# A change to a kernel

A Trainium2 kernel in Tile. Each change is traced through the code before it is run; then its result is given, and at the end why.

## The inputs

From the reference program:

~~~python
D_MODEL = 1024
BATCH = 1
SEQ = 512
DEPTH = 1
SSD_EXPAND = 2
D_INNER = SSD_EXPAND * D_MODEL
SSD_HEAD_DIM = 64
SSD_HEADS = D_INNER // SSD_HEAD_DIM
SSD_GROUPS = 4
SSD_HEADS_PER_GROUP = SSD_HEADS // SSD_GROUPS
D_STATE = 128
D_CONV = 5
SSD_CHUNK = 128
CONV_DIM = D_INNER + 2 * SSD_GROUPS * D_STATE
NORM_EPS = 1e-5
ATTN_HEAD_DIM = 64
DIL_PATTERNS = ((128, 1), (512, 4), (2048, 16))
N_PATTERNS = len(DIL_PATTERNS)
HEADS_PER_PATTERN = 4
ATTN_HEADS = N_PATTERNS * HEADS_PER_PATTERN
ATTN_WIDTH = ATTN_HEADS * ATTN_HEAD_DIM
ATTN_OUT_WIDTH = HEADS_PER_PATTERN * ATTN_HEAD_DIM
D_FF = 4 * D_MODEL
N_BRANCHES = 2
IN_SPLITS = (D_INNER, CONV_DIM, SSD_HEADS, SSD_HEADS, ATTN_WIDTH, ATTN_WIDTH, ATTN_WIDTH, N_BRANCHES * D_MODEL)
IN_COLS = sum(IN_SPLITS)
kernel_name = "hybrid_ssd_dilated_attn_gated_deepnorm"
_drawn_inputs = setup_inputs
def setup_inputs(seed: int = 0) -> dict:
    key = jax.random.key(seed)
    ks = jax.random.split(key, 24)
    beta = (8.0 * DEPTH) ** -0.25
    nrm = lambda k, shape: jax.random.normal(k, shape, dtype=jnp.float32)
    def dt_bias(k):
        dt = jnp.exp(jax.random.uniform(k, (SSD_HEADS,), minval=math.log(1e-3), maxval=math.log(1e-1)))
        return dt + jnp.log(-jnp.expm1(-dt))
    return {
        "x": nrm(ks[0], (BATCH, SEQ, D_MODEL)),
        "w_in": nrm(ks[1], (D_MODEL, IN_COLS)) * D_MODEL ** -0.5,
        "b_gate": 0.02 * nrm(ks[2], (N_BRANCHES * D_MODEL,)),
        "conv_w": nrm(ks[3], (D_CONV, CONV_DIM)) * D_CONV ** -0.5,
        "conv_b": 0.02 * nrm(ks[4], (CONV_DIM,)),
        "dt_bias_f": dt_bias(ks[5]),
        "dt_bias_b": dt_bias(ks[6]),
        "a_log_f": jnp.log(jax.random.uniform(ks[7], (SSD_HEADS,), minval=1.0, maxval=16.0)),
        "a_log_b": jnp.log(jax.random.uniform(ks[8], (SSD_HEADS,), minval=1.0, maxval=16.0)),
        "d_skip": 1.0 + 0.1 * nrm(ks[9], (SSD_HEADS,)),
        "ssd_norm_w": 1.0 + 0.1 * nrm(ks[10], (D_INNER,)),
        "w_proj_ssd": nrm(ks[11], (D_INNER, D_MODEL)) * D_INNER ** -0.5 * beta,
        "w_proj_attn": nrm(ks[12], (ATTN_OUT_WIDTH, D_MODEL)) * ATTN_OUT_WIDTH ** -0.5 * beta,
        "w_out": nrm(ks[13], (D_MODEL, D_MODEL)) * D_MODEL ** -0.5 * beta,
        "ln1_g": 1.0 + 0.1 * nrm(ks[14], (D_MODEL,)),
        "ln1_b": 0.02 * nrm(ks[15], (D_MODEL,)),
        "w_up": nrm(ks[16], (D_MODEL, D_FF)) * D_MODEL ** -0.5 * beta,
        "w_down": nrm(ks[17], (D_FF, D_MODEL)) * D_FF ** -0.5 * beta,
        "ln2_g": 1.0 + 0.1 * nrm(ks[18], (D_MODEL,)),
        "ln2_b": 0.02 * nrm(ks[19], (D_MODEL,)),
    }
def setup_inputs(seed=0):
    import zlib
    import numpy as np
    out = dict(_drawn_inputs(seed))
    spreads = {}
    factors = {'b_gate': 8.0,
     'conv_b': 8.0,
     'd_skip': 6.31,
     'ssd_norm_w': 3.61,
     'ln1_b': 2.86,
     'ln2_b': 2.859}
    for name, (base, spread) in spreads.items():
        noise = np.random.default_rng([zlib.crc32(name.encode()), seed]).standard_normal(out[name].shape)
        drawn = base * np.exp(spread * noise) if base else spread * noise
        out[name] = __import__('jax').numpy.asarray(drawn.astype(out[name].dtype))
    for name, factor in factors.items():
        out[name] = (out[name] * factor).astype(out[name].dtype)
    return out
~~~

## The kernel

This version passes the check below.

~~~python
import math
from contextlib import ExitStack
import numpy as np
import concourse.bass as bass
import concourse.tile as tile
from concourse import mybir
from concourse._compat import with_exitstack
F32 = mybir.dt.float32
F32R = mybir.dt.float32r
AF = mybir.ActivationFunctionType
ALU = mybir.AluOpType
AX = mybir.AxisListType
P = 128
S = 512
D = 1024
KT = D // P
NCH = S // P
HEADS = 32
GROUPS = 4
HD = 64
EPS = 1e-5
ALPHA = 2.0 ** 0.25
NEG = -1e30
NU, ND = 4, 4
QT = 1.36
CS = 3
WARM = 11
PRIO = 100
TAIL = 4
QT = 1.36
QUOTA = [4, 4, 5, 15]
V_CW, V_CB, V_BG, V_DSK, V_NW = 0, 120, 144, 160, 176
def f32(ap):
    return ap.bitcast(F32)
@with_exitstack
def hybrid_layer_kernel(ctx: ExitStack, tc: tile.TileContext, t: dict, out: bass.AP):
    nc = tc.nc
    act, dve, pool, pe, dma = nc.scalar, nc.vector, nc.gpsimd, nc.tensor, nc.sync
    const = ctx.enter_context(tc.tile_pool(name="const", bufs=1))
    wp = ctx.enter_context(tc.tile_pool(name="wp", bufs=2))
    dram = ctx.enter_context(tc.tile_pool(name="dram", bufs=1, space=bass.MemoryType.DRAM))
    tri = const.tile([P, 6, P], F32, name="tri")
    vec = const.tile([P, 192], F32, name="vec")
    dtv = const.tile([P, P], F32, name="dtv")
    epsv = const.tile([P, 32], F32, name="epsv")
    pool.memset(epsv[:, 0:1], 4.0 * EPS)
    pool.memset(epsv[:, 1:2], EPS)
    ident, t_le, t_ge, t_gt, t_lt, ones = (tri[:, i, :] for i in range(6))
    dr_acr = dram.tile([64, S], F32, name="dr_acr")
    dr_ear = dram.tile([64, S], F32, name="dr_ear")
    dr_qk = dram.tile([12, P, S], F32, name="dr_qk")
    dr_v = dram.tile([S, 768], F32, name="dr_v")
    dr_gate = dram.tile([16, P, S], F32, name="dr_gate")
    dr_st = dram.tile([S, 8], F32, name="dr_st")
    dr_w0 = dram.tile([S, 4], F32, name="dr_w0")
    fillers = [("q", j) for j in range(6)] + [("k", j) for j in range(6)] + [("g", j) for j in range(16)]
    def col_tile(kind, j):
        base = {"z": 0, "x": 16, "B": 32, "C": 36, "q": 40, "k": 46, "g": 52}[kind]
        return t["w_in"][base + j]
    class Stream:
        def __init__(self):
            self.srcs, self.raw, self.hl, self.n = [], {}, {}, 0
        def add(self, ap, width=1024, hold=None):
            self.srcs.append((ap, width, hold))
        def load(self, i):
            if i < len(self.srcs) and i not in self.raw:
                ap, width, hold = self.srcs[i]
                r = wp.tile([P, 1024], F32, name=f"wraw{i}", tag="wraw", bufs=3)
                dma.dma_start(r[:, :width], ap)
                self.raw[i] = r
        def prep(self, i):
            if i < len(self.srcs) and i not in self.hl:
                self.load(i)
                ap, width, hold = self.srcs[i]
                if hold and hold[0] not in held:
                    return
                r = self.raw[i]
                if hold:
                    h = held[hold[0]].tile([P, 1024], F32R, name=f"wh{i}", tag=f"h{hold[1]}", bufs=1)
                    l = held[hold[0]].tile([P, 1024], F32R, name=f"wl{i}", tag=f"l{hold[1]}", bufs=1)
                else:
                    h = wp.tile([P, 1024], F32R, name=f"wh{i}", tag="wh", bufs=2)
                    l = wp.tile([P, 1024], F32R, name=f"wl{i}", tag="wl", bufs=2)
                with tc.high_priority(PRIO):
                    act.copy(h[:, :width], r[:, :width])
                    dve.tensor_sub(l[:, :width], r[:, :width], f32(h[:, :width]))
                self.hl[i] = (h, l)
        def get(self, ahead=1):
            i = self.n
            self.n += 1
            self.prep(i)
            for j in range(i, i + 4):
                self.load(j)
            for j in range(i + 1, i + 1 + ahead):
                self.prep(j)
            return self.hl.pop(i)
    held = {}
    ws = Stream()
    def mm3(ps, ls, rs, first=True, last=True):
        n = len(ls)
        for i, ((lh, ll), (rh, rl)) in enumerate(zip(ls, rs)):
            pe.matmul(ps, lh, rh, start=(first and i == 0), stop=False)
            pe.matmul(ps, lh, rl, start=False, stop=False)
            ins = pe.matmul(ps, ll, rh, start=False, stop=(last and i == n - 1))
        return ins
    edge = ctx.enter_context(tc.tile_pool(name="edge", bufs=1, side="right"))
    edge.tile([P, 56], F32, name="edge")
    yp_ctx = ExitStack()
    yp = yp_ctx.enter_context(tc.tile_pool(name="yp", bufs=1, side="right"))
    ys = [yp.tile([P, S], F32, name=f"y{j}", tag="y", bufs=17) for j in range(16)]
    ps_ctx = ExitStack()
    psp = ps_ctx.enter_context(tc.tile_pool(name="psp", bufs=2, space=bass.MemoryType.PSUM))
    def ps_tile(tag, name, bufs):
        return psp.tile([P, 512], F32, name=name, tag=tag, bufs=bufs)
    pa = ExitStack()
    xp = pa.enter_context(tc.tile_pool(name="xp", bufs=1))
    sp = pa.enter_context(tc.tile_pool(name="sp", bufs=2))
    plan0 = [("B", 0), ("C", 0)] + [("x", j) for j in range(4)]
    mix = []
    nf = 0
    for g in range(GROUPS):
        conv = [] if g == 3 else [("B", g + 1), ("C", g + 1)] + [("x", 4 * g + 4 + j) for j in range(4)]
        light = [] if g else [("z", j) for j in range(4)]
        nz = [] if g == 3 else [("z", 4 * g + 4 + j) for j in range(4)]
        fl = fillers[nf:nf + QUOTA[g]]
        nf += QUOTA[g]
        while nz or fl:
            light += fl[:1] + nz[:1]
            fl, nz = fl[1:], nz[1:]
        seq, na, nb = [], len(light), len(conv)
        while light or conv:
            if light and (not conv or (na - len(light)) * (nb + 1) <= (nb - len(conv) + 1) * (na - 1)):
                seq.append(light.pop(0))
            else:
                seq.append(conv.pop(0))
        mix.append(seq)
    for k in range(KT):
        ws.add(t["w_vd"][k], 832)
    for k, j in plan0 + mix[0] + mix[1] + mix[2] + mix[3]:
        ws.add(col_tile(k, j))
    xh = [xp.tile([P, S], F32R, name=f"xh{k}") for k in range(KT)]
    xl = [xp.tile([P, S], F32R, name=f"xl{k}") for k in range(KT)]
    xs_hl = list(zip(xh, xl))
    warm = sp.tile([P, S], mybir.dt.bfloat16, name="warm", tag="sq", bufs=2)
    dve.memset(warm, 0.0)
    ps_w = ps_tile("tp", "ps_warm", 3)
    for _ in range(WARM):
        pe.matmul(ps_w, warm[:, :P], warm, start=True, stop=True)
    xr = []
    for k in range(KT):
        xr.append(sp.tile([P, S], F32, name=f"xr{k}", tag="x", bufs=8))
        dma.dma_start(xr[k], t["xT"][:, k, :])
        if k < 3:
            ws.load(k)
    dma.dma_start(vec, t["vec"])
    dma.dma_start(dtv, t["dtv"].to_broadcast([P, P]))
    dma.dma_start(tri, t["tri"])
    def split_x(k):
        if k < KT:
            with tc.high_priority(PRIO):
                act.copy(xh[k], xr[k])
                dve.tensor_sub(xl[k], xr[k], f32(xh[k]))
    dve.tensor_scalar(vec[:, V_CW:V_DSK], vec[:, V_CW:V_DSK], 0.5, None, op0=ALU.mult)
    tok = const.tile([P, NCH, P], F32, name="tok")
    acr = const.tile([P, NCH, 64], F32, name="acr")
    wdec = const.tile([P, NCH, 64], F32, name="wdec")
    etot = const.tile([P, NCH, 64], F32, name="etot")
    def v_dt_stage():
        pv = [ps_tile("mm", f"ps_va{i}", 3) for i in range(3)] + [ps_tile("tp", "ps_va3", 3)]
        pd = [ps_tile("tp", f"ps_vb{i}", 3) for i in range(2)] + [ps_tile("y", f"ps_vb{i}", 2) for i in (2, 3)]
        split_x(0)
        ws.prep(0)
        split_x(1)
        for k in range(KT):
            wh, wl = ws.get()
            split_x(k + 2)
            for i in range(NCH):
                xk = [(xh[k][:, i * P:(i + 1) * P], xl[k][:, i * P:(i + 1) * P])]
                mm3(pv[i], xk, [(wh[:, :512], wl[:, :512])], k == 0, k == KT - 1)
                mm3(pd[i][:, :320], xk, [(wh[:, 512:832], wl[:, 512:832])], k == 0, k == KT - 1)
        na = sp.tile([P, 64], F32, name="na", tag="acc", bufs=2)
        act.activation(na, dtv[:, 64:128], AF.Exp)
        dve.tensor_scalar(na, na, -1.0, None, op0=ALU.mult)
        tl = lambda n: sp.tile([P, NCH, 64], F32, name="dt" + n, tag=n, bufs={"G1": 4, "U": 2, "sq": 2}.get(n, 1))
        xb, e, w1, d1 = tl("G1"), tl("G2"), tl("U"), tl("sq")
        for i in range(NCH):
            dve.tensor_add(xb[:, i, :], pd[i][:, 256:320], dtv[:, 0:64])
            vs = sp.tile([P, 2, S], F32, name=f"vs{i}", tag="bc", bufs=2).rearrange("p a s -> p (a s)")
            act.copy(vs[:, 512:768], pd[i][:, 0:256])
            act.copy(vs[:, 0:512], pv[i])
            dma.dma_start(dr_v[i * P:(i + 1) * P, :], vs[:, :768])
        act.activation(e, xb, AF.Abs)
        act.activation(e, e, AF.Exp, scale=-1.0)
        dve.tensor_scalar(w1, e, 1.0, None, op0=ALU.add)
        dve.scalar_tensor_tensor(e, w1, -1.0, e, op0=ALU.add, op1=ALU.subtract)
        act.activation(w1, w1, AF.Ln)
        act.activation(d1, w1, AF.Exp, scale=-1.0)
        dve.tensor_mul(e, e, d1)
        dve.tensor_sub(w1, w1, e)
        dve.scalar_tensor_tensor(tok[:, :, 0:64], xb, 0.0, w1, op0=ALU.max, op1=ALU.add)
        dve.tensor_mul(tok[:, :, 64:128], tok[:, :, 0:64], na.unsqueeze(1).to_broadcast([P, NCH, 64]))
    def cumsum_stage():
        pc = ps_tile("tp", "ps_cum", 3)
        p4 = pc.rearrange("p (a c m) -> p a c m", a=2, c=NCH)
        af, ab = tok[:, :, 64:96], tok[:, :, 96:128]
        pe.matmul(p4[:, 0, :, 0:32], t_le, af, start=True, stop=True)
        pe.matmul(p4[:, 0, :, 32:64], t_ge, ab, start=True, stop=True)
        pe.matmul(p4[:, 1, :, 0:32], t_gt, af, start=True, stop=True)
        pe.matmul(p4[:, 1, :, 32:64], t_lt, ab, start=True, stop=True)
        act.copy(acr, p4[:, 0])
        act.activation(wdec, p4[:, 1], AF.Exp)
        dve.tensor_mul(wdec, wdec, tok[:, :, 0:64])
        pq = ps_tile("tp", "ps_tot", 3)
        pe.matmul(pq[:, :256].rearrange("p (c m) -> p c m", c=NCH), ones, tok[:, :, 64:128], start=True, stop=True)
        act.activation(etot.rearrange("p c m -> p (c m)"), pq[:, :256], AF.Exp)
        pr = ps_tile("tp", "ps_row", 3)
        for c in range(NCH):
            pe.transpose(pr[:64, c * P:(c + 1) * P], acr[:, c, :], ident)
        dve.tensor_scalar(acr[:, :, 32:64], acr[:, :, 32:64], -1.0, None, op0=ALU.mult)
        rows = sp.tile([64, S], F32, name="rows", tag="xw", bufs=1)
        act.copy(rows, pr[:64, :])
        dma.dma_start(dr_acr, rows)
        erows = sp.tile([64, S], F32, name="erows", tag="xwh", bufs=2)
        act.activation(erows, pr[:64, :], AF.Exp)
        dma.dma_start(dr_ear, erows)
    fm = {}
    def conv_silu(ps, ci, dst):
        w = lambda k: vec[:, V_CW + ci * 5 + k:V_CW + ci * 5 + k + 1]
        acc = sp.tile([P, S], F32, name=f"acc{ci}", tag="acc", bufs=2)
        act.activation(acc, ps, AF.Identity, bias=vec[:, V_CB + ci:V_CB + ci + 1], scale=w(2))
        for k, (o0, o1, i0, i1) in ((0, (2, S, 0, S - 2)), (1, (1, S, 0, S - 1)), (3, (0, S - 1, 1, S)), (4, (0, S - 2, 2, S))):
            dve.scalar_tensor_tensor(acc[:, o0:o1], ps[:, i0:i1], w(k), acc[:, o0:o1], op0=ALU.mult, op1=ALU.add)
        act.activation(dst, acc, AF.Tanh)
        dve.scalar_tensor_tensor(dst, dst, 1.0, acc, op0=ALU.add, op1=ALU.mult)
    def tile_task(kind, j):
        wh, wl = ws.get()
        ps = ps_tile("mm", f"ps_{kind}{j}", 3)
        for k in range(0, KT, 2):
            last_mm[0] = mm3(ps, [(wh[:, q * P:(q + 1) * P], wl[:, q * P:(q + 1) * P]) for q in (k, k + 1)], xs_hl[k:k + 2], k == 0, k == KT - 2)
            if k < KT - 2:
                yield QT
        evict(kind, j, ps)
        yield QT
    def evict(kind, j, ps):
        if kind == "x":
            dst = sp.tile([P, S], F32, name=f"x{j}", tag="x", bufs=8)
            conv_silu(ps, j, dst)
            fm["x", j] = dst
        elif kind in "BC":
            dst = sp.tile([P, S], F32, name=f"{kind}{j}", tag=kind, bufs=2)
            conv_silu(ps, (16 if kind == "B" else 20) + j, dst)
            fm[kind, j] = dst
        elif kind == "z":
            th = ys[j]
            act.activation(th, ps, AF.Tanh, scale=0.5)
            dve.scalar_tensor_tensor(th, th, 1.0, ps, op0=ALU.add, op1=ALU.mult)
        elif kind == "g":
            st = xp.tile([P, S], F32, name=f"g{j}", tag="stage", bufs=2)
            act.activation(st, ps, AF.Tanh, scale=0.5, bias=vec[:, V_BG + j:V_BG + j + 1])
            dma.dma_start(dr_gate[j], st)
        else:
            st = xp.tile([P, S], F32, name=f"{kind}{j}", tag="stage", bufs=2)
            sc = 0.125 if kind == "q" else 1.0
            if j < 2:
                act.activation(st, ps, AF.Copy, scale=sc)
            else:
                act.activation(st.rearrange("p (r i) -> p i r", r=4), ps.rearrange("p (i r) -> p i r", r=4), AF.Copy, scale=sc)
            dma.dma_start(dr_qk[{"q": 0, "k": 6}[kind] + j], st)
    last_mm = [None]
    def bg(seq):
        for k, j in seq:
            yield from tile_task(k, j)
    ch = lambda c: slice(c * P, (c + 1) * P)
    h3 = lambda ap: ap.rearrange("p (h d) -> p h d", h=8)
    tail = {}
    def norm(g):
        sq = tail[g]
        ps = ps_tile("tp", f"ps_ms{g}", 3)
        for c in range(NCH):
            pe.matmul(ps[:, c:c + 1], sq[:, ch(c)], ones[:, 0:1], start=True, stop=True)
        rr = sp.tile([P, NCH], F32, name=f"rr{g}", tag="rr", bufs=1)
        act.activation(rr, ps[:, 0:NCH], AF.Sqrt, bias=epsv[:, 0:1], scale=1.0 / 512.0)
        dve.reciprocal(rr, rr)
        yield 6.0
        ps = ps_tile("tp", f"ps_rr{g}", 3)
        for c in range(NCH):
            pe.matmul(ps[:, ch(c)], rr[:, c:c + 1].to_broadcast([P, P]), ident, start=True, stop=True)
        for j in range(4 * g, 4 * g + 4):
            dve.scalar_tensor_tensor(ys[j], ys[j], vec[:, V_NW + j:V_NW + j + 1], ps, op0=ALU.mult, op1=ALU.mult)
    def y_out(g, pr, xt, ms, be, sqs):
        j = 4 * g + pr
        py = ps_tile("y", f"ps_y{j}", 2)
        for c in range(NCH):
            for hh in range(2):
                hs = slice((pr * 2 + hh) * HD, (pr * 2 + hh + 1) * HD)
                pe.matmul(py[hh * HD:(hh + 1) * HD, ch(c)], xt[c][:, hs], ms[hh][:, ch(c)], start=True, stop=True)
        yt = sp.tile([P, S], F32, name=f"yt{j}", tag="acc", bufs=2)
        dve.scalar_tensor_tensor(yt, fm["x", j], vec[:, V_DSK + j:V_DSK + j + 1], py, op0=ALU.mult, op1=ALU.add)
        pool.tensor_add(yt, yt, be[:, 0, :])
        dve.tensor_mul(ys[j], ys[j], yt)
        sq = sp.tile([P, S], F32, name=f"sq{j}", tag="sq", bufs=2)
        act.activation(sq, ys[j], AF.Square)
        if pr:
            pool.tensor_add(sq, sq, sqs[-1])
        sqs.append(sq)
        tail[g] = sq
    late = [None]
    def ssd(g):
        xs = [fm["x", 4 * g + j] for j in range(4)]
        B, C = fm["B", g], fm["C", g]
        ps = ps_tile("tp", f"ps_bt{g}", 3)
        for c in range(NCH):
            pe.transpose(ps[:, ch(c)], B[:, ch(c)], ident)
        bth = sp.tile([P, S], F32R, name=f"bth{g}", tag="bth", bufs=1)
        btl = sp.tile([P, S], F32R, name=f"btl{g}", tag="btl", bufs=1)
        act.copy(bth, ps)
        dve.tensor_sub(btl, ps, f32(bth))
        ps = ps_tile("tp", f"ps_cb{g}", 3)
        for c in range(NCH):
            pe.matmul(ps[:, ch(c)], B[:, ch(c)], C[:, ch(c)], start=True, stop=True)
        cb = []
        for i, m in enumerate((t_le, t_ge)):
            cbm = sp.tile([P, NCH, P], F32, name=f"cb{i}_{g}", tag=f"cb{i}", bufs=1)
            dve.tensor_mul(cbm, ps.rearrange("p (c l) -> p c l", c=NCH), m.unsqueeze(1).to_broadcast([P, NCH, P]))
            cb.append(cbm)
        yield 3.0 if g else 10.0
        if late[0]:
            y_out(*late[0])
        yield 1.5
        xt = []
        for c in range(NCH):
            ps = ps_tile("tp", f"ps_xt{g}_{c}", 3)
            for j in range(4):
                pe.transpose(ps[:, ch(j)], xs[j][:, ch(c)], ident)
            xtok = sp.tile([P, S], F32, name=f"xt{g}_{c}", tag="xt", bufs=4)
            act.copy(xtok, ps)
            xt.append(xtok)
            yield 1.0
        bc = lambda ap: ap.unsqueeze(2).to_broadcast([P, 8, HD])
        prev = {}
        nrm = norm(g - 1) if g else iter(())
        steps = [(i, d, i if d == 0 else 3 - i) for i in range(3) for d in range(2)]
        xws = []
        def weigh(i, d, c):
            hs = slice(d * 32 + g * 8, d * 32 + g * 8 + 8)
            xw = sp.tile([P, S], F32, name=f"xw{g}_{d}_{c}", tag="xw", bufs=1)
            dve.tensor_mul(h3(xw), h3(xt[c]), bc(wdec[:, c, hs]))
            xwh = sp.tile([P, S], F32R, name=f"xwh{g}_{d}_{c}", tag="xwh", bufs=2)
            xwl = sp.tile([P, S], F32R, name=f"xwl{g}_{d}_{c}", tag="xwl", bufs=2)
            ins = act.copy(xwh, xw)
            dve.tensor_sub(xwl, xw, f32(xwh))
            xws.append((xwh, xwl))
            return ins
        weigh(*steps[0])
        for n, (i, d, c) in enumerate(steps):
            hs = slice(d * 32 + g * 8, d * 32 + g * 8 + 8)
            if n < 5:
                ins = weigh(*steps[n + 1])
            yield 3.0
            ps = ps_tile("tp", f"ps_st{g}_{d}_{c}", 3)
            mm3(ps, [(bth[:, ch(c)], btl[:, ch(c)])], [xws[n]])
            nx = c + 1 if d == 0 else c - 1
            pv = sp.tile([P, S], F32, name=f"pv{g}_{d}_{nx}", tag="pv", bufs=6)
            if i == 0:
                act.copy(pv, ps)
            else:
                pool.tensor_mul(h3(pv), h3(prev[d, c]), bc(etot[:, c, hs]))
                dve.tensor_add(pv, pv, ps)
            prev[d, nx] = pv
            if n in (2, 5):
                next(nrm, None)
        yield 2.0
        def head(pr, hh, bcs):
            h = g * 8 + pr * 2 + hh
            U = sp.tile([P, S], F32, name=f"U{h}", tag="U", bufs=2)
            G1 = sp.tile([P, S], F32, name=f"G1_{h}", tag="G1", bufs=4)
            G2 = sp.tile([P, S], F32, name=f"G2_{h}", tag="G2", bufs=1)
            for c in range(NCH):
                act.activation(U[:, ch(c)], bcs[1][:, hh, ch(c)], AF.Identity, bias=acr[:, c, 32 + h:33 + h])
            for c in range(NCH):
                dve.scalar_tensor_tensor(U[:, ch(c)], bcs[0][:, hh, ch(c)], acr[:, c, h:h + 1], U[:, ch(c)], op0=ALU.subtract, op1=ALU.min)
            act.activation(U, U, AF.Exp)
            for c in range(NCH):
                act.activation(G1[:, ch(c)], cb[0][:, c, :], AF.Copy, scale=tok[:, c, h:h + 1])
                act.activation(G2[:, ch(c)], cb[1][:, c, :], AF.Copy, scale=tok[:, c, 32 + h:33 + h])
            dve.tensor_add(G1, G1, G2)
            dve.tensor_mul(G1, G1, U)
            return G1
        sqs = []
        pend = None
        for pr in range(4):
            h0 = g * 8 + pr * 2
            j = 4 * g + pr
            bcs = []
            for d in range(2):
                b2 = sp.tile([P, 2, S], F32, name=f"bc{g}_{pr}_{d}", tag="bc", bufs=2)
                dma.dma_start(b2, dr_acr[d * 32 + h0:d * 32 + h0 + 2, :].rearrange("(o h) s -> o h s", o=1).to_broadcast([P, 2, S]))
                bcs.append(b2)
            be = sp.tile([P, 2, S], F32, name=f"be{g}_{pr}", tag="be", bufs=2)
            for hh in range(2):
                dma.dma_start(be[hh * HD:(hh + 1) * HD], dr_ear.rearrange("(d h) s -> h d s", d=2)[h0 + hh:h0 + hh + 1].to_broadcast([HD, 2, S]))
            po = [ps_tile("tp", f"ps_yo{j}_{d}", 3) for d in range(2)]
            for d in range(2):
                for c in range(1 - d, NCH - d):
                    pe.matmul(po[d][:, ch(c)], prev[d, c][:, pr * P:(pr + 1) * P], C[:, ch(c)], start=True, stop=True)
            dve.tensor_mul(be[:, 0, P:], be[:, 0, P:], po[0][:, P:])
            dve.tensor_mul(be[:, 0, :P], be[:, 1, :P], po[1][:, :P])
            dve.tensor_mul(be[:, 1, P:S - P], be[:, 1, P:S - P], po[1][:, P:S - P])
            pool.tensor_add(be[:, 0, P:S - P], be[:, 0, P:S - P], be[:, 1, P:S - P])
            ms = []
            with tc.issue_after(ins.ins):
                ms.append(head(pr, 0, bcs))
            yield 7.0
            if pend:
                y_out(*pend)
            ms.append(head(pr, 1, bcs))
            yield 7.0
            pend = (g, pr, xt, ms, be, sqs)
        late[0] = pend
    def run(a, b, ta, tb):
        ua = ub = 0.0
        a, b = iter(a), iter(b)
        la = lb = True
        while la or lb:
            if la and (not lb or ua / ta <= ub / tb):
                try:
                    ua += next(a)
                except StopIteration:
                    la = False
            else:
                try:
                    ub += next(b)
                except StopIteration:
                    lb = False
    v_dt_stage()
    for n, _ in enumerate(bg(plan0)):
        if n == 4 * CS + 3:
            with tc.issue_after(last_mm[0].ins):
                cumsum_stage()
    with tc.manual_schedule(engines={mybir.EngineType.PE}):
        for g in range(GROUPS):
            rest = len(mix[g]) - (TAIL if g == 3 else 0)
            run(ssd(g), bg(mix[g][:rest]), 86.5 if g else 93.5, 4 * QT * rest)
        y_out(*late[0])
        for n, (k, j) in enumerate(mix[3][rest:]):
            for _ in tile_task(k, j):
                pass
            if n == 0:
                nrm = norm(3)
            if n in (1, 2):
                next(nrm, None)
    pa.close()
    a_order = [(d, i) for i in range(2) for d in range(3)] + [(d, i) for d in range(3, 8) for i in range(2)]
    for n, (d, i) in enumerate(a_order):
        if n == 12:
            for q in range(2):
                ws.add(t["w_pa"][q], hold=("wb", q))
        ws.add(t["w_ps"][d, i])
    for k in range(4):
        ws.add(t["w_out"][k])
        ws.add(t["w_out"][4 + k], hold=("wo", k))
        ws.add(t["w_up"][k], hold=("wu", k))
    mp = ExitStack()
    mx = mp.enter_context(tc.tile_pool(name="mx", bufs=1, reuse_waits="tile"))
    mixa = [mx.tile([P, S], F32, name=f"mixa{d}", tag="mix", bufs=9) for d in range(8)]
    mixl = []
    ath = [mx.tile([P, S], F32R, name=f"ath{i}") for i in range(2)]
    atl = [mx.tile([P, S], F32R, name=f"atl{i}") for i in range(2)]
    yhp = yp_ctx.enter_context(tc.tile_pool(name="yhp", bufs=1, side="right", reuse_waits="tile"))
    gp = yp_ctx.enter_context(tc.tile_pool(name="gp", bufs=2, side="right", reuse_waits="tile"))
    yh = [yhp.tile([P, S], F32R, name=f"yh{j}") for j in range(16)]
    yl = []
    for j in range(16):
        yl.append(yp.tile([P, S], F32R, name=f"yl{j}", tag="y", bufs=17))
        act.copy(yh[j], ys[j])
        dve.tensor_sub(yl[j], ys[j], f32(yh[j]))
    y_hl = list(zip(yh, yl))
    at_ctx = ExitStack()
    ap = at_ctx.enter_context(tc.tile_pool(name="ap", bufs=1, reuse_waits="tile"))
    def attention():
        vc = ap.tile([P, 4, 512], F32, name="vc")
        acs = [ap.tile([P, S], F32, name=f"ac{i}", tag="vf", bufs=2) for i in range(2)]
        v0 = ap.tile([P, 5, 256], F32, name="v0")
        qk = {}
        def load_qk(n):
            qk[n] = [ap.tile([P, S], F32, name=f"{x}{n}", tag=x, bufs=2) for x in "qk"]
            dma.dma_start(qk[n][0], dr_qk[n])
            dma.dma_start(qk[n][1], dr_qk[6 + n])
        load_qk(0)
        b0 = ap.tile([P, 4, 256], F32, name="b0")
        dma.dma_start(b0, t["bias0"])
        load_qk(1)
        b12 = ap.tile([P, 8, P], F32, name="b12")
        dma.dma_start(b12, t["bias12"])
        st0 = ap.tile([P, NCH, 2, 4], F32, name="st0")
        stc = ap.tile([P, 2, 2, 4, 4], F32, name="stc")
        nm0 = ap.tile([P, NCH, 4], F32, name="nm0")
        nmc = ap.tile([P, 2, 4, 4], F32, name="nmc")
        pt0 = {}
        ptc = {}
        kr = [(max(0, P * b - 64), min(S, P * b + 192)) for b in range(NCH)]
        yield 4.0
        def pair_tiles(n, name):
            tag, bufs = (("tp", 3), ("y", 2))[n]
            return [ps_tile(tag, f"{name}_{hh}", bufs) for hh in range(2)]
        for i in range(2):
            qf, kf = qk[i]
            for bp in range(2):
                pss = pair_tiles(bp, f"ps_s0_{i}{bp}")
                for bb in range(2):
                    b = bp * 2 + bb
                    k0, k1 = kr[b]
                    o = k0 - (P * b - 64)
                    for hh in range(2):
                        pr = slice(hh * HD, (hh + 1) * HD)
                        pe.matmul(pss[hh][:, bb * 256 + o:bb * 256 + o + k1 - k0], qf[pr, b * P:(b + 1) * P], kf[pr, k0:k1], start=True, stop=True)
                for hh in range(2):
                    jj = 2 * i + hh
                    for bb in range(2):
                        b = bp * 2 + bb
                        k0, k1 = kr[b]
                        w, o = k1 - k0, k0 - (P * b - 64)
                        pt = ap.tile([P, 256], F32, name=f"pt0_{jj}{b}")
                        dve.tensor_add(pt[:, :w], pss[hh][:, bb * 256 + o:bb * 256 + o + w], b0[:, jj, o:o + w])
                        dve.reduce_max(st0[:, b, 0, jj:jj + 1], pt[:, :w], axis=AX.X)
                        nm = nm0[:, b, jj:jj + 1]
                        dve.tensor_scalar(nm, st0[:, b, 0, jj:jj + 1], -1.0, None, op0=ALU.mult)
                        act.activation(pt[:, :w], pt[:, :w], AF.Exp, bias=nm, accum_out=st0[:, b, 1, jj:jj + 1])
                        pt0[jj, b] = pt
                yield 3.5
        dma.dma_start(vc, dr_v.rearrange("(i r) d -> i r d", r=4)[:, :, 0:512])
        dma.dma_start(v0[:, 1:4, :], dr_v[64:448, 512:768].rearrange("(c p) d -> p c d", p=P))
        dma.dma_start(v0[0:64, 0, :], dr_v[0:64, 512:768])
        dma.dma_start(v0[0:64, 4, :], dr_v[448:512, 512:768])
        dma.dma_start(dr_st.rearrange("(b p) m -> p b m", p=P), st0.rearrange("p b a j -> p b (a j)"))
        for gg in range(2):
            for i in range(2):
                tl = 2 + gg * 2 + i
                load_qk(tl)
                qf, kf = qk[tl]
                pss = pair_tiles(i, f"ps_s{tl}")
                for r in range(4):
                    rs = slice(r * P, (r + 1) * P)
                    for hh in range(2):
                        pr = slice(hh * HD, (hh + 1) * HD)
                        pe.matmul(pss[hh][:, rs], qf[pr, rs], kf[pr, rs], start=True, stop=True)
                for hh in range(2):
                    jj = i * 2 + hh
                    pt = ap.tile([P, 4, P], F32, name=f"pt{tl}_{hh}")
                    dve.tensor_add(pt, pss[hh].rearrange("p (r k) -> p r k", r=4), b12[:, gg * 4 + jj:gg * 4 + jj + 1, :].to_broadcast([P, 4, P]))
                    ms = stc[:, gg, 0, :, jj]
                    dve.reduce_max(ms, pt, axis=AX.X)
                    nm = nmc[:, gg, jj, :]
                    dve.tensor_scalar(nm, ms, -1.0, None, op0=ALU.mult)
                    for r in range(4):
                        act.activation(pt[:, r, :], pt[:, r, :], AF.Exp, bias=nm[:, r:r + 1], accum_out=stc[:, gg, 1, r, jj:jj + 1])
                    ptc[gg, jj] = pt
                yield 4.0
        s0 = ap.tile([P, 4, 2, 4], F32, name="s0")
        dma.dma_start(s0, dr_st.rearrange("(i r) (a j) -> i r a j", r=4, a=2))
        mxx = ap.tile([P, 4, 4], F32, name="mxx")
        m = [s0[:, :, 0, :], stc[:, 0, 0], stc[:, 1, 0]]
        den = [s0[:, :, 1, :], stc[:, 0, 1], stc[:, 1, 1]]
        dve.tensor_tensor(mxx, m[1], m[2], op=ALU.max)
        dve.tensor_tensor(mxx, mxx, m[0], op=ALU.max)
        wg = ap.tile([P, 3, 4, 4], F32, name="wg")
        td = ap.tile([P, 3, 4, 4], F32, name="td")
        for q in range(3):
            dve.tensor_sub(wg[:, q], m[q], mxx)
        act.activation(wg, wg, AF.Exp)
        for q in range(3):
            dve.tensor_mul(td[:, q], wg[:, q], den[q])
        dve.tensor_add(td[:, 0], td[:, 0], td[:, 1])
        dve.tensor_add(td[:, 0], td[:, 0], td[:, 2])
        dve.reciprocal(td[:, 0], td[:, 0])
        for q in range(3):
            dve.tensor_mul(wg[:, q], wg[:, q], td[:, 0])
        dma.dma_start(dr_w0.rearrange("(i r) j -> i r j", r=4), wg[:, 0])
        w0 = ap.tile([P, NCH, 4], F32, name="w0")
        dma.dma_start(w0, dr_w0.rearrange("(b p) j -> p b j", p=P))
        yield 9.0
        pcl, pn = {}, {}
        nt = [0]
        def tt_tile(name):
            nt[0] += 1
            return ap.tile([P, 4, P], F32, name=name, tag=("q", "k", "tt")[nt[0] % 3], bufs=2)
        def class_t(i, hh, gg):
            jj = 2 * i + hh
            pt = ptc[gg, jj]
            dve.tensor_mul(pt, pt, wg[:, 1 + gg, :, jj].unsqueeze(2).to_broadcast([P, 4, P]))
            ps = ps_tile("tp", f"ps_pt{gg}_{jj}", 3)
            for r in range(4):
                pe.transpose(ps[:, r * P:(r + 1) * P], pt[:, r, :], ident)
            tt = tt_tile(f"tt{gg}_{jj}")
            act.copy(tt.rearrange("p r q -> p (r q)"), ps)
            return tt
        def class_v(i, ptt):
            pcl[i] = ps_tile("y", f"ps_ac{i}", 2)
            for r in range(4):
                for gg in range(2):
                    for hh in range(2):
                        v = vc[:, r, (gg * 2 + i) * P + hh * HD:(gg * 2 + i) * P + (hh + 1) * HD]
                        pe.matmul(pcl[i][hh * HD:(hh + 1) * HD, r * P:(r + 1) * P], v, ptt[hh, gg][:, r, :], start=(gg == 0), stop=(gg == 1))
        cuts = [[(0, 64, 0), (64, 192, 1)], [(0, 128, 1), (128, 256, 2)], [(0, 128, 2), (128, 256, 3)], [(0, 128, 3), (128, 192, 4)]]
        def near_t(i, b):
            w = kr[b][1] - kr[b][0]
            for hh in range(2):
                pt = pt0[2 * i + hh, b]
                dve.tensor_scalar(pt[:, :w], pt[:, :w], w0[:, b, 2 * i + hh:2 * i + hh + 1], None, op0=ALU.mult)
            ps = ps_tile("tp", f"ps_pn{i}_{b}", 3)
            tt = tt_tile(f"tn{i}_{b}")
            for hh in range(2):
                for q, (c0, c1, ck) in enumerate(cuts[b]):
                    pe.transpose(ps[:c1 - c0, (q * 2 + hh) * P:(q * 2 + hh + 1) * P], pt0[2 * i + hh, b][:, c0:c1], ident)
            if all(c1 - c0 == P for c0, c1, _ in cuts[b]):
                act.copy(tt.rearrange("p r q -> p (r q)"), ps)
            else:
                for q, (c0, c1, ck) in enumerate(cuts[b]):
                    act.copy(tt[:c1 - c0, 2 * q:2 * q + 2, :], ps[:c1 - c0, q * 256:(q + 1) * 256].rearrange("p (h q) -> p h q", h=2))
            return tt
        def near_v(i, b, tt):
            if b == 0:
                pn[i] = ps_tile("y", f"ps_an{i}", 2)
            for q, (c0, c1, ck) in enumerate(cuts[b]):
                for hh in range(2):
                    pr = slice(hh * HD, (hh + 1) * HD)
                    n = c1 - c0
                    pe.matmul(pn[i][pr, b * P:(b + 1) * P], v0[:n, ck, (2 * i + hh) * HD:(2 * i + hh + 1) * HD], tt[:n, q * 2 + hh, :], start=(q == 0), stop=(q == 1))
            if b == NCH - 1:
                merge(i)
        def merge(i):
            ac = acs[i]
            act.copy(ac.rearrange("p (i r) -> p i r", r=4), pcl[i].rearrange("p (r i) -> p i r", r=4))
            dve.tensor_add(ac, ac, pn[i])
            act.copy(ath[i], ac)
            dve.tensor_sub(atl[i], ac, f32(ath[i]))
        todo = []
        def later():
            while todo:
                todo.pop(0)()
        for i in range(2):
            tts = {}
            for hh in range(2):
                for gg in range(2):
                    tts[hh, gg] = class_t(i, hh, gg)
                    yield 1.4
            later()
            todo.append(lambda i=i, tts=tts: class_v(i, tts))
            for b in range(NCH):
                tt = near_t(i, b)
                yield 2.4
                later()
                todo.append(lambda i=i, b=b, tt=tt: near_v(i, b, tt))
        later()
    ps_a = {}
    def proj_a(d, i):
        wh, wl = ws.get()
        if i == 0:
            ps_a[d] = ps_tile("mm", f"ps_pa{d}", 3)
        ps = ps_a[d]
        for k in range(0, 8, 2):
            mm3(ps, [(wh[:, q * P:(q + 1) * P], wl[:, q * P:(q + 1) * P]) for q in (k, k + 1)], y_hl[i * 8 + k:i * 8 + k + 2], first=(i == 0 and k == 0), last=(i == 1 and k == 6))
            if k < 6:
                yield QT
        if i == 1:
            ga = gp.tile([P, S], F32, name=f"ga{d}", tag="ga", bufs=3)
            dma.dma_start(ga, dr_gate[d])
            dve.scalar_tensor_tensor(mixa[d], ga, 1.0, ps, op0=ALU.add, op1=ALU.mult)
        yield QT
    def proj_b(d):
        wh, wl = wb[d // 4]
        o = (d % 4) * 2
        gb = gp.tile([P, S], F32, name=f"gb{d}", tag="ga", bufs=3)
        dma.dma_start(gb, dr_gate[8 + d])
        ps = ps_tile("tp", f"ps_pb{d}", 3)
        mm3(ps, [(wh[:, (o + k) * P:(o + k + 1) * P], wl[:, (o + k) * P:(o + k + 1) * P]) for k in range(2)], list(zip(ath, atl)))
        mb = gp.tile([P, S], F32, name=f"mb{d}", tag="ga", bufs=3)
        dve.scalar_tensor_tensor(mb, gb, 1.0, ps, op0=ALU.add, op1=ALU.mult)
        dve.tensor_add(mb, mb, mixa[d])
        mixl.append(mx.tile([P, S], F32R, name=f"mixl{d}", tag="mix", bufs=9))
        act.copy(mixh[d], mb)
        dve.tensor_sub(mixl[d], mb, f32(mixh[d]))
    def proj_bg(order):
        for d, i in order:
            yield from proj_a(d, i)
    with tc.manual_schedule(engines={mybir.EngineType.PE}):
        run(attention(), proj_bg(a_order[:12]), 73.0, 48 * QT)
    at_ctx.close()
    mh = mp.enter_context(tc.tile_pool(name="mh", bufs=1, reuse_waits="tile"))
    mixh = [mh.tile([P, S], F32R, name=f"mixh{d}") for d in range(8)]
    held["wo"] = mp.enter_context(tc.tile_pool(name="wop", bufs=1, reuse_waits="tile"))
    wb_ctx = ExitStack()
    held["wb"] = wb_ctx.enter_context(tc.tile_pool(name="wbp", bufs=1, reuse_waits="tile"))
    wb = [ws.get() for _ in range(2)]
    for d, i, bs in ((6, 0, (0, 1)), (6, 1, (2, 3)), (7, 0, (4, 5)), (7, 1, (6, 7))):
        for _ in proj_a(d, i):
            pass
        for q in bs:
            proj_b(q)
    wb_ctx.close()
    yp_ctx.close()
    ps_ctx.close()
    lp = ctx.enter_context(tc.tile_pool(name="lp", bufs=1, side="right", reuse_waits="tile"))
    h1 = [lp.tile([P, D], F32, name=f"h1_{i}") for i in range(4)]
    hth = lp.tile([P, KT, S], F32R, name="hth")
    htl = lp.tile([P, KT, S], F32R, name="htl")
    lng = []
    def load_ln(i):
        g = lp.tile([P, 2, D], F32, name=f"ln{i}", tag="ln", bufs=1)
        dma.dma_start(g, t["ln"][2 * i:2 * i + 2].rearrange("(o a) d -> o a d", o=1).to_broadcast([P, 2, D]))
        return g
    def layer_norm(r, g, eps, tag):
        st = lp.tile([P, 2, 6], F32, name=f"st{tag}", tag="bst", bufs=2)
        mv = lp.tile([P, 32], F32, name=f"mv{tag}", tag="bmv", bufs=2)
        for i in range(2):
            dve.bn_stats(st[:, i, :], r[:, i * 512:(i + 1) * 512])
        dve.bn_aggr(mv[:, 0:2], st)
        act.activation(mv[:, 1:2], mv[:, 1:2], AF.Sqrt, bias=epsv[:, eps:eps + 1])
        dve.reciprocal(mv[:, 1:2], mv[:, 1:2])
        dve.scalar_tensor_tensor(r, r, mv[:, 0:1], g[:, 0, :], op0=ALU.subtract, op1=ALU.mult)
        dve.scalar_tensor_tensor(r, r, mv[:, 1:2], g[:, 1, :], op0=ALU.mult, op1=ALU.add)
    for f in range(2):
        for i in range(16):
            if f or i >= NU:
                ws.add(t["w_up"][f * 16 + i])
        for c in range(2):
            for i in range(8):
                ws.add(t["w_dn"][f, c, i], hold=("dn", i) if (f, c) == (1, 1) and i >= 8 - ND else None)
    pw = ctx.enter_context(tc.tile_pool(name="pw", bufs=1, space=bass.MemoryType.PSUM, reuse_waits="tile"))
    def bank(n, name):
        return pw.tile([P, 512], F32, name=name, tag=f"b{n}", bufs=1)
    rot = [3, 4, 0, 1, 6, 7, 5, 2]
    nrot = [0]
    def next_bank(name):
        nrot[0] += 1
        return bank(rot[(nrot[0] - 1) % 8], name)
    pso_b = [(6, 7), (5, 2), (3, 4), (0, 1)]
    pso_t = [bank(n, f"ps_o{n}") for n in range(8)]
    pso = [[pso_t[n] for n in b] for b in pso_b]
    def out_mm(i, k, wh, wl):
        ts_ = slice(i * P, (i + 1) * P)
        for c in range(2):
            cs = slice(c * 512, (c + 1) * 512)
            mm3(pso[i][c], [(mixh[k][:, ts_], mixl[k][:, ts_])], [(wh[:, cs], wl[:, cs])], first=(k == 0), last=(k == KT - 1))
    wu_ctx = ExitStack()
    held["wu"] = wu_ctx.enter_context(tc.tile_pool(name="wu", bufs=1, side="right", reuse_waits="tile"))
    wo, wu = [], []
    for k in range(4):
        w = ws.get(3)
        wo.append(ws.get(2))
        wu.append(ws.get(1))
        for i in range(4):
            out_mm(i, k, *w)
        if k == 0:
            g1 = load_ln(0)
        dma.dma_start(h1[k], t["x"][k * P:(k + 1) * P, :])
    def out_tail(i):
        for k in range(4):
            out_mm(i, 4 + k, *wo[k])
        for c in range(2):
            cs = slice(c * 512, (c + 1) * 512)
            dve.scalar_tensor_tensor(h1[i][:, cs], h1[i][:, cs], 2.0 * ALPHA, pso[i][c], op0=ALU.mult, op1=ALU.add)
        layer_norm(h1[i], g1, 0, f"a{i}")
    def h1_transpose(i):
        ts_ = slice(i * P, (i + 1) * P)
        for q in range(2):
            ps = bank(pso_b[i][q], f"ps_ht{i}{q}")
            for k in range(4):
                pe.transpose(ps[:, k * P:(k + 1) * P], h1[i][:, (q * 4 + k) * P:(q * 4 + k + 1) * P], ident)
            hs = hth[:, q * 4:q * 4 + 4, ts_]
            p3 = ps.rearrange("p (k s) -> p k s", k=4)
            act.copy(hs, p3)
            dve.tensor_sub(htl[:, q * 4:q * 4 + 4, ts_], p3, f32(hs))
    ht_hl = [(hth[:, k, :], htl[:, k, :]) for k in range(KT)]
    pre = []
    def up_mm(ps, wh, wl, ts_):
        mm3(ps[:, ts_], [(wh[:, k * P:(k + 1) * P], wl[:, k * P:(k + 1) * P]) for k in range(KT)], [(h[:, ts_], l[:, ts_]) for h, l in ht_hl])
    def up_first(i):
        pre.append(bank((6, 7, 5, 2)[i], f"ps_u0_{i}"))
        up_mm(pre[i], *wu[i], slice(0, 256))
    out_tail(0)
    out_tail(1)
    out_tail(2)
    h1_transpose(0)
    out_tail(3)
    h1_transpose(1)
    up_first(0)
    up_first(1)
    h1_transpose(2)
    up_first(2)
    up_first(3)
    h1_transpose(3)
    mp.close()
    fp = ctx.enter_context(tc.tile_pool(name="fp", bufs=1, reuse_waits="tile"))
    def ln_half(i, c, mv):
        cs = slice(c * 512, (c + 1) * 512)
        dve.scalar_tensor_tensor(h1[i][:, cs], h1[i][:, cs], mv[:, 0:1], g2[:, 0, cs], op0=ALU.subtract, op1=ALU.mult)
        dve.scalar_tensor_tensor(h1[i][:, cs], h1[i][:, cs], mv[:, 1:2], g2[:, 1, cs], op0=ALU.mult, op1=ALU.add)
        dma.dma_start(out[i * P:(i + 1) * P, cs], h1[i][:, cs])
    st2 = [lp.tile([P, 3, 6], F32, name=f"st2_{i}") for i in range(4)]
    for f in range(2):
        ff = []
        if f == 0:
            g2 = load_ln(1)
        for i in range(16):
            if f == 0 and i < NU:
                ps = pre[i]
                up_mm(ps, *wu[i], slice(256, 512))
            else:
                ps = next_bank(f"ps_u{f}_{i}")
                up_mm(ps, *ws.get(), slice(0, 512))
            rl = fp.tile([P, S], F32, name=f"rl{f}_{i}", tag="rl", bufs=2)
            fh = fp.tile([P, S], F32R, name=f"fh{f}_{i}", tag="fh", bufs=17)
            fl = fp.tile([P, S], F32R, name=f"fl{f}_{i}", tag="fl", bufs=17)
            act.activation(rl, ps, AF.Relu)
            dve.tensor_mul(rl, rl, rl)
            act.copy(fh, rl)
            dve.tensor_sub(fl, rl, f32(fh))
            ff.append((fh, fl))
        if f == 0:
            wu_ctx.close()
            held["dn"] = ctx.enter_context(tc.tile_pool(name="dn", bufs=1, side="right", reuse_waits="tile"))
        for c in range(2):
            cs = slice(c * 512, (c + 1) * 512)
            tail = ND if (f, c) == (1, 1) else 0
            pss = [[next_bank(f"ps_d{f}_{c}_{i}_{q}") for q in range(2 if tail and i == 3 else 1)] for i in range(4)]
            def down_mm(i, kp, w, parts=(0, 1)):
                ts_ = slice(i * P, (i + 1) * P)
                n = 512 // len(pss[i])
                for q in range(len(pss[i])):
                    if q in parts:
                        for kk in range(2):
                            k = kp * 2 + kk
                            ws_ = slice(kk * 512 + q * n, kk * 512 + q * n + n)
                            mm3(pss[i][q][:, :n], [(ff[k][0][:, ts_], ff[k][1][:, ts_])], [(w[0][:, ws_], w[1][:, ws_])], first=(k == 0), last=(k == 15))
            for kp in range(8 - tail):
                w = ws.get()
                for i in range(4):
                    down_mm(i, kp, w)
            wt = [ws.get() for _ in range(tail)]
            for i in range(4):
                for part in ((0,), (1,)) if len(pss[i]) > 1 else ((0, 1),):
                    for q in range(tail):
                        down_mm(i, 8 - tail + q, wt[q], part)
                if f == 0:
                    dve.scalar_tensor_tensor(h1[i][:, cs], h1[i][:, cs], ALPHA, pss[i][0], op0=ALU.mult, op1=ALU.add)
                else:
                    n = 512 // len(pss[i])
                    for q, ps in enumerate(pss[i]):
                        hs = slice(c * 512 + q * n, c * 512 + q * n + n)
                        dve.tensor_add(h1[i][:, hs], h1[i][:, hs], ps[:, :n])
                        dve.bn_stats(st2[i][:, c + q, :], h1[i][:, hs])
                if tail:
                    mv = lp.tile([P, 32], F32, name=f"mvb{i}", tag="bmv", bufs=2)
                    dve.bn_aggr(mv[:, 0:2], st2[i][:, :2 + i // 3, :])
                    act.activation(mv[:, 1:2], mv[:, 1:2], AF.Sqrt, bias=epsv[:, 1:2])
                    dve.reciprocal(mv[:, 1:2], mv[:, 1:2])
                    ln_half(i, 0, mv)
                    ln_half(i, 1, mv)
def _constants():
    i = np.arange(P)
    le = (i[:, None] <= i[None, :]).astype(np.float32)
    ge, gt, lt = le.T, 1.0 - le, 1.0 - le.T
    tri = np.stack([np.eye(P), le, ge, gt, lt, np.ones((P, P))], axis=1).astype(np.float32)
    slopes = (2.0 ** (-8.0 * np.arange(1, 13) / 12)).astype(np.float32)
    d0 = np.abs(np.arange(256)[None, :] - 64 - i[:, None])
    b0 = np.where(d0[:, None, :] <= 64, -slopes[None, :4, None] * d0[:, None, :].astype(np.float32), NEG)
    dc = np.abs(i[:, None] - i[None, :])
    b1 = np.where(dc[:, None, :] <= 64, -slopes[None, 4:8, None] * (4 * dc)[:, None, :].astype(np.float32), NEG)
    ok2 = (i[:, None] % 4 == i[None, :] % 4)[:, None, :]
    b2 = np.where(ok2, -slopes[None, 8:12, None] * (4 * dc)[:, None, :].astype(np.float32), NEG)
    return tri, b0.astype(np.float32), np.concatenate([b1, b2], axis=1).astype(np.float32)
def _layout(a):
    c = np.ascontiguousarray
    def cols(w):
        k, n = w.shape
        return c(w.reshape(k // P, P, n // P, P).transpose(2, 1, 0, 3)).reshape(n // P, P, k)
    x = a["x"][0]
    w = a["w_in"]
    o = {}
    o["x"] = c(x)
    o["xT"] = c(x.T.reshape(KT, P, S).transpose(1, 0, 2))
    o["w_in"] = cols(np.concatenate([w[:, :5120], w[:, 5184:6720], w[:, 7488:]], axis=1))
    o["w_vd"] = c(np.concatenate([w[:, 6976:7488], w[:, 6720:6976], w[:, 5120:5184]], axis=1)).reshape(KT, P, 832)
    pp = lambda v: v.reshape(-1, P).T
    cw = a["conv_w"].T.reshape(24, P, 5).transpose(1, 0, 2).reshape(P, 120)
    dsk = np.repeat(a["d_skip"], HD)
    o["vec"] = c(np.concatenate([cw, pp(a["conv_b"]), pp(a["b_gate"]), pp(dsk), pp(a["ssd_norm_w"])], axis=1))
    o["dtv"] = c(np.concatenate([a["dt_bias_f"], a["dt_bias_b"], a["a_log_f"], a["a_log_b"]])).reshape(1, P)
    o["w_ps"] = c(cols(a["w_proj_ssd"]).reshape(8, P, 2, D).transpose(0, 2, 1, 3))
    o["w_pa"] = c(cols(a["w_proj_attn"]).reshape(2, 4, P, 256).transpose(0, 2, 1, 3)).reshape(2, P, 1024)
    o["w_out"] = c(a["w_out"].reshape(KT, P, D))
    o["w_up"] = cols(a["w_up"])
    o["w_dn"] = c(a["w_down"].reshape(2, 8, 2, P, 2, 512).transpose(0, 4, 1, 3, 2, 5)).reshape(2, 2, 8, P, 1024)
    o["ln"] = c(np.stack([a["ln1_g"], a["ln1_b"], a["ln2_g"], a["ln2_b"]]))
    o["tri"], o["bias0"], o["bias12"] = _constants()
    return o
def kernel(**inputs):
    import concourse.bacc as _bacc
    from concourse.bass_utils import run_bass_kernel_spmd as _run
    nc = _bacc.Bacc("TRN2", target_bir_lowering=False, num_devices=1)
    arrays, aps = {}, {}
    for name, a in _layout({k: np.asarray(v) for k, v in inputs.items()}).items():
        arrays[f"in_{name}_dram"] = a
        aps[name] = nc.dram_tensor(f"in_{name}_dram", a.shape, mybir.dt.from_np(a.dtype), kind="ExternalInput").ap()
    out = nc.dram_tensor("out_0_dram", (S, D), F32, kind="ExternalOutput").ap()
    with tile.TileContext(nc) as tc:
        hybrid_layer_kernel(tc, aps, out)
    r = _run(nc, [arrays], core_ids=[0])
    return np.asarray(r.results[0]["out_0_dram"]).reshape(1, S, D)
~~~

## The check

Each version is built for the chip and then run in the instruction-level simulator with its race detector on. The run must end, and the outputs must be finite and agree with the reference within bounds. A version can fail by a data race, a semaphore race, a deadlock, NaN or inf, wrong values, a read of memory that it has not written, or a refusal by the build. The simulator fills memory that was never written with NaN and refuses most reads of bytes that still belong to an earlier tile. Tile gives a tile its slot at its first write; tiles of one tag take their slots in the order in which the code first writes them, while other ready work may be reordered; a deadlock over slots is found when the kernel is built. The race detector takes semaphore waits and drains, with what follows from them, as order. Queue order serves between TensorE's matmuls and transposes, except in the row-tile case below; on another engine it does not order a compute instruction's write after an earlier compute instruction's read, whatever the distance. It also counts as data races, when nothing orders them, two engines on one PSUM bank and 32-partition quadrant, reads included; two matmuls from different row tiles of one tiling mode into one bank and quadrant; and two Pool instructions in which different Q7 cores both read or both write the same 16 partitions, the cores being counted from each operand's start partition. A wait on an engine's compute instruction covers its earlier compute instructions. Most reads of SBUF or PSUM bytes last written under another tensor's name are refused, padding included.

## Change 1, to the kernel above

~~~diff
--- before.py
+++ after.py
@@ -94,6 +94,11 @@
             for j in range(i + 1, i + 1 + ahead):
                 self.prep(j)
             return self.hl.pop(i)
+    def transpose_halves(outs, ins):
+        for n, block in enumerate(ins):
+            for q in range(2):
+                r = slice(q * 64, q * 64 + 64)
+                pe.transpose(outs[q][:, n * 64:n * 64 + 64], block[r, :], ident[r, r])
     held = {}
     ws = Stream()
     def mm3(ps, ls, rs, first=True, last=True):
@@ -328,14 +333,14 @@
             y_out(*late[0])
         yield 1.5
         xt = []
-        for c in range(NCH):
-            ps = ps_tile("tp", f"ps_xt{g}_{c}", 3)
-            for j in range(4):
-                pe.transpose(ps[:, ch(j)], xs[j][:, ch(c)], ident)
-            xtok = sp.tile([P, S], F32, name=f"xt{g}_{c}", tag="xt", bufs=4)
-            act.copy(xtok, ps)
-            xt.append(xtok)
-            yield 1.0
+        for c in (0, 2):
+            pss = [ps_tile("tp", f"ps_xt{g}_{c + q}", 3) for q in range(2)]
+            transpose_halves(pss, [xs[j][:, ch(c + q)] for q in range(2) for j in range(4)])
+            xtok = sp.tile([P, 2, S], F32, name=f"xt{g}_{c}", tag="xt", bufs=2)
+            for q in range(2):
+                act.copy(xtok.rearrange("p c (j q d) -> p (c j) q d", q=2, d=64)[:, :, q, :], pss[q].rearrange("p (n d) -> p n d", d=64))
+            xt += [xtok[:, 0, :], xtok[:, 1, :]]
+            yield 2.0
         bc = lambda ap: ap.unsqueeze(2).to_broadcast([P, 8, HD])
         prev = {}
         nrm = norm(g - 1) if g else iter(())
@@ -763,14 +768,13 @@
         layer_norm(h1[i], g1, 0, f"a{i}")
     def h1_transpose(i):
         ts_ = slice(i * P, (i + 1) * P)
+        pss = [bank(pso_b[i][q], f"ps_ht{i}{q}") for q in range(2)]
+        transpose_halves(pss, [h1[i][:, k * P:(k + 1) * P] for k in range(KT)])
         for q in range(2):
-            ps = bank(pso_b[i][q], f"ps_ht{i}{q}")
-            for k in range(4):
-                pe.transpose(ps[:, k * P:(k + 1) * P], h1[i][:, (q * 4 + k) * P:(q * 4 + k + 1) * P], ident)
-            hs = hth[:, q * 4:q * 4 + 4, ts_]
-            p3 = ps.rearrange("p (k s) -> p k s", k=4)
-            act.copy(hs, p3)
-            dve.tensor_sub(htl[:, q * 4:q * 4 + 4, ts_], p3, f32(hs))
+            hs = slice(ts_.start + q * 64, ts_.start + q * 64 + 64)
+            p3 = pss[q].rearrange("p (k s) -> p k s", k=KT)
+            act.copy(hth[:, :, hs], p3)
+            dve.tensor_sub(htl[:, :, hs], p3, f32(hth[:, :, hs]))
     ht_hl = [(hth[:, k, :], htl[:, k, :]) for k in range(KT)]
     pre = []
     def up_mm(ps, wh, wl, ts_):
~~~

### Trace

1. Hunks in order.
 - A new helper `transpose_halves(outs, ins)`: for each block it issues two fp32 PE transposes, one per 64-row half, into `outs[0]` and `outs[1]`.
 - `ssd`: four single-chunk transposes become two passes over a pair of chunks. Tag `tp` stays at 3 bufs, tag `xt` goes from 4 tiles `[P, S]` to 2 tiles `[P, 2, S]`, and the yields change from four of 1.0 to two of 2.0.
 - `h1_transpose`: both banks `pso_b[i][0..1]` are taken first, the split is now by token half instead of by k half, and the writes to `hth` and `htl` become `[:, :, hs]`.

2. Are the helper's operands legal? The input `block[r, :]` is `[64, 128]` and `ident[r, r]` is `[64, 64]`, both starting at partition 0 or 64. The output is `[128, 64]` from partition 0. With `out = in.T @ identity`, K=64, M=128 and N=64, so the shapes agree. `ident[64:128, 64:128]` is the diagonal block of `np.eye(P)`, so it is itself an identity. Both operands start in the same row half. All are F32 and the output is PSUM F32.

3. Do two row tiles meet in one bank? The half at rows 0–63 and the half at rows 64–127 are different row tiles, and the Trainium skill's PSUM page says that those may not write one bank and quadrant together. The line is `outs[q][:, n * 64:n * 64 + 64]`. All q=0 writes go to `outs[0]`, all q=1 writes to `outs[1]`. In `ssd` these are two live `[P, 512]` F32 tiles, 2 KiB each, hence two banks. In `h1_transpose(0)` they are tags b6 and b7. Within one bank all eight writes are of one row tile, in queue order: n=0 writes columns 0–63, n=3 columns 192–255, n=7 columns 448–511. All 512 columns are written before any read.

4. Can a bank's previous or next user overlap a row tile without a wait? In `ssd`, the tp order is bt, cb, xt0, xt1, xt2, xt3. With three slots that is A, B, C, A, B, C, if they are freed in that order. The first write of xt1 into A follows the reads of bt by `act.copy(bth, ps)` and `dve.tensor_sub(btl, ...)`; xt2 into B follows the two masked `tensor_mul` reads of cb; xt3 into C follows the ACT copy of xt0. Each reader waited for the bank's earlier PE writes, so the reuse is ordered through another engine, not merely by the PE queue. `ps_warm` has no reader, but the tp tiles after it are full-row ones, long before these transposes.

5. Could the doubled allocation of tp deadlock? Only two tiles are held at once out of three, and each is freed by one ACT copy whose inputs are the eight transposes. The second pair needs two slots freed, likely those of xt0 and cb; neither depends on later PE work. The `mm` and `y` tags are separate.

6. Does the larger `xt` tile change slots? Before, 4 × 2 KiB; now 2 × 4 KiB, so the space is equal. For g=1, chunk pair 0 reuses group 0's pair 0. Its readers are `weigh` and the `y_out` calls. The last is `y_out(*late[0])`, written before the loop and thus earlier in the manual PE order. No reader of the old tile stands behind its new writer. In g=0 both slots are new.

7. Is the layout of `xt` kept? The list order is `for q in range(2) for j in range(4)`, so n = 4·(chunk offset) + j. The destination `"p c (j q d) -> p (c j) q d"` has c step 512 with 4 j of step 128; 4 × 128 = 512, so (c j) is one regular dim of 8. For n=0, q=0 the destination is chunk c, columns 0–63; n=3, q=1 gives columns 448–511; n=7, q=1 gives the second chunk's 448–511. The old code put channel m of x tile j at column 128j + m; here m = 64q + d, the same place. Two copies cover all 1024 columns. `xt += [...]` restores indices 0–3 in order, each `[P, 512]`, as `h3` and `y_out` need. Readers on DVE and PE see the same tile name, with both ACT copies tracked as writers.

8. Does the changed yield order matter? The sum remains 4.0. The interleaved `bg` matmuls only shift by a few quanta, and the transposes need nothing from them: x tiles of group g were evicted in the previous group or in `plan0`. In groups 1 and 2 the last of the x slots that `bg` wants is freed by the late `y_out`, which remains earlier. No cycle appears.

9. `h1_transpose(i)`: block k is `h1[i][:, k*P:(k+1)*P]`, tokens on partitions. Half q holds tokens 64q to 64q+63, and the result is features × tokens at columns 64k onward. Is the destination right? `hs` starts at `ts_.start + q * 64`; for i=0, q=1 it is 64–127, for i=3, q=1 it is 448–511. `p3` and `hth[:, :, hs]` are both `[P, 8, 64]`. Feature k·128+p, token s lands at `hth[p, k, s]`, as before. The `tensor_sub` reads one PSUM operand and the F32 view of the just-copied `hth`, which satisfies the one-PSUM-input rule.

10. Are both banks free when taken up front? `out_tail(i)` precedes `h1_transpose(i)` for every i, and its two DVE reads consume both `pso[i][c]`. Order: transposes 0 on 6, 7; transposes 1 on 5, 2; `up_first(0)` on 6 and `up_first(1)` on 7, after ACT and DVE read those banks. `up_first` reads tokens 0–255, all written by i=0 and 1, both halves. Transposes 2 use 3, 4 and transposes 3 use 0, 1; `next_bank` begins at 3 afterwards. ACT and DVE both read `ps_ht`, but the subtraction needs the ACT copy's `hth`, so the two reads of one bank are ordered by data.

11. Are PSUM accumulate bits disturbed? A later transpose's clear touches bits, not data, and no accumulation group is open in these banks, so the 64-column pieces stand.

12. Weighing: the riskiest new access is the alternating row-tile write, closed by `outs[q]` naming a separate bank per half. Layouts, slots and orders all close. A remaining small doubt is builder acceptance of the split-and-merge rearrange. The forecast is that the version passes.

Verdict before the run: it passes the check (chance of passing: 90 in 100).

### Result

The version passed the check. It also gave the right result on a Trainium2 chip.

## Why change 1 passed

A near version failed with a data race:

~~~text
PsumBankConflict: PSUM bank conflict (core 0): PE WRITE(ps_xt0_0_835) and the earlier PE WRITE(ps_xt0_0_835) both use PSUM bank 0, partitions 0-31, and nothing orders them: the earlier instruction is PE instruction #436 and engine PE is only synchronized with PE instructions through #399. PSUM collision: two Tensor Engine matmuls from different row tiles (stationary operands at SBUF partitions 0 and 64, tiling mode 64x128) write the same PSUM bank quadrant (partitions 0-127 and 0-127) without ordering. The PE array runs different row tiles of one tiling mode concurrently; on trn2 this is NRT error 1004 (PSUM_COLLISION) at 4 or more fp32 columns per matmul and silently wrong sums at 1-2 colum [cut]
~~~

From that version to this one (the hunks that bear on the fault; one other is left out):

~~~diff
--- before.py
+++ after.py
@@ -95,4 +95,9 @@
                 self.prep(j)
             return self.hl.pop(i)
+    def transpose_halves(outs, ins):
+        for n, block in enumerate(ins):
+            for q in range(2):
+                r = slice(q * 64, q * 64 + 64)
+                pe.transpose(outs[q][:, n * 64:n * 64 + 64], block[r, :], ident[r, r])
     held = {}
     ws = Stream()
@@ -329,19 +334,12 @@
         yield 1.5
         xt = []
-        half = (slice(0, 64), slice(64, 128))
         for c in (0, 2):
             pss = [ps_tile("tp", f"ps_xt{g}_{c + q}", 3) for q in range(2)]
-            for turn in range(2):
-                for j in range(4):
-                    for q in range(2):
-                        r = half[turn ^ q]
-                        pe.transpose(pss[q][:, j * P + r.start:j * P + r.stop], xs[j][r, ch(c + q)], ident[r, r])
-                if turn == 0:
-                    yield 1.0
+            transpose_halves(pss, [xs[j][:, ch(c + q)] for q in range(2) for j in range(4)])
+            xtok = sp.tile([P, 2, S], F32, name=f"xt{g}_{c}", tag="xt", bufs=2)
             for q in range(2):
-                xtok = sp.tile([P, S], F32, name=f"xt{g}_{c + q}", tag="xt", bufs=4)
-                act.copy(xtok, pss[q])
-                xt.append(xtok)
-            yield 1.0
+                act.copy(xtok.rearrange("p c (j q d) -> p (c j) q d", q=2, d=64)[:, :, q, :], pss[q].rearrange("p (n d) -> p n d", d=64))
+            xt += [xtok[:, 0, :], xtok[:, 1, :]]
+            yield 2.0
         bc = lambda ap: ap.unsqueeze(2).to_broadcast([P, 8, HD])
         prev = {}
~~~

The riskiest place is the pair of half-height transposes. `r = slice(q * 64, q * 64 + 64)` gives stationary operands at partitions 0 and 64, which are two row tiles, and the Trainium skill's PSUM page says different row tiles may not write one bank at the same time. TensorE queue order does not serve between them.

What keeps it right is `outs[q][:, n * 64:n * 64 + 64]`: the output tile is chosen by the same `q` that chooses the row half, so until it changes hands each bank takes writes from one row tile only. The split is then undone at eviction, by `"p c (j q d) -> p (c j) q d"` in `ssd` and by `hs = slice(ts_.start + q * 64, ts_.start + q * 64 + 64)` in `h1_transpose`.

The near version chose the half with `r = half[turn ^ q]` and wrote it to `pss[q]`. Bank `pss[0]` took rows 0–63 at turn 0 and rows 64–127 at turn 1. The message names this: two PE writes to `ps_xt0_0`, operands at partitions 0 and 64, tiling mode 64x128, with PE synchronized only through #399. Within a turn the halves went to separate banks, so the pair can only come from the switch of turn, which has no wait.

When a PSUM bank used by these transposes changes hands, ACT or DVE reads of the old tile stand between.

The trace in hindsight. Step 3 decided it: one row half per bank. Step 4 added the slot handover through readers on other engines, and step 7 the restored layout; recounted, eight blocks of 64 columns fill 512, and n=3, q=1 lands at 448–511. The result settles the doubt in step 12 about the builder accepting the split-and-merge rearrange, and the deadlock question of step 5. The chip result agrees with the simulator here.

To carry over. When a transpose or matmul is split into row halves at partitions 0 and 64, check that each PSUM bank and 32-partition quadrant receives only one half until a wait (here on another engine's read) or an explicit drain on TensorE separates it from the other.
